# A change to a kernel

A Trainium2 kernel in raw Bass. Each change is traced through the code before it is run; then its result is given, and at the end why.

## The inputs

From the reference program:

~~~python
D_MODEL = 1024
BATCH = 1
SEQ = 256
DEPTH = 2
PLE_DIM = 256
D_FF = 2816
LN_EPS = 1e-5
DEEPNORM_ALPHA = (2 * DEPTH) ** 0.25
DEEPNORM_BETA = (8 * DEPTH) ** -0.25
MACARON_W = 0.5
RW_HEADS = 8
RW_HEAD = 64
RW_WIDTH = RW_HEADS * RW_HEAD
RW_DECAY_LORA = 64
RW_AAA_LORA = 64
RW_GATE_LORA = 160
RW_GN_EPS = 1e-5 * RW_HEAD
GLA_HEADS = 4
GLA_DK = 64
GLA_DV = 128
GLA_GATE_LORA = 16
GLA_GATE_NORM = 16.0
GLA_CHUNK = 64
GDN_HEADS = 4
GDN_DK = 128
GDN_DV = 128
GDN_CONV = 4
GDN_CHUNK = 64
HEAD_NORM_EPS = 1e-6
L2_EPS = 1e-6
N_BRANCH = 3
BRANCH_WIDTH = 512
RW_SPLITS = (RW_WIDTH, RW_WIDTH, RW_WIDTH, RW_DECAY_LORA, RW_AAA_LORA, RW_GATE_LORA)
GLA_SPLITS = (GLA_HEADS * GLA_DK, GLA_HEADS * GLA_DK, GLA_HEADS * GLA_DV, GLA_GATE_LORA, GLA_HEADS * GLA_DV)
GDN_QKV = GDN_HEADS * (2 * GDN_DK + GDN_DV)
GDN_SPLITS = (GDN_QKV, GDN_HEADS, GDN_HEADS, GDN_HEADS * GDN_DV)
RW_IN = sum(RW_SPLITS)
D_IN = sum(GROUP_SPLITS)
GRID_W = 64
CTX_LEN = 256
N_MIXERS = 2
def setup_inputs(seed=0):
    out = dict(first_inputs(seed))
    for name, value in second_inputs(seed + 1).items():
        if name != "x":
            out[name + "_2"] = value
    return out
def setup_inputs(seed=0):
    import zlib
    import numpy as np
    out = dict(_drawn_inputs(seed))
    spreads = {}
    factors = {'rw_w2': 8.0,
     'rw_a0': 8.0,
     'rw_a2': 3.638,
     'rw_k_k': 8.0,
     'rw_k_a': 8.0,
     'rw_r_k': 3.361,
     'rw_gn_g': 8.0,
     'rw_gn_b': 8.0,
     'gla_gk_w2': 8.0,
     'gla_norm_g': 8.0,
     'gdn_a_log': 3.57,
     'gdn_norm_g': 8.0,
     'ctx_2': 2.802,
     'norm_mix_w_2': 3.761,
     'attn_q_norm_2': 8.0,
     'attn_k_norm_2': 8.0,
     'hgrn_out_norm_2': 6.819,
     'norm_ffn_w_2': 3.311}
    for name, (base, spread) in spreads.items():
        noise = np.random.default_rng([zlib.crc32(name.encode()), seed]).standard_normal(out[name].shape)
        drawn = base * np.exp(spread * noise) if base else spread * noise
        out[name] = jnp.asarray(drawn.astype(out[name].dtype))
    for name, factor in factors.items():
        out[name] = (out[name] * factor).astype(out[name].dtype)
    return out
~~~

## The kernel

This version passes the check below. Parts that the changes do not touch are left out, as marked.

~~~python
from contextlib import ExitStack
import numpy as np
import concourse.bass as bass
from concourse import mybir
F32 = mybir.dt.float32
U32 = mybir.dt.uint32
ACT = mybir.ActivationFunctionType
ALU = mybir.AluOpType
AX = mybir.AxisListType
P = 128
D = 1024
KT = D // P
SEQ = 256
CTX = 256
DEPTH = 2
# ... lines 16 to 18 left out
ALPHA = (2 * DEPTH) ** 0.25
C = 64
LEVELS = [1, 2, 4, 8, 16, 32]
RING = 3
# ... lines 23 to 31 left out
        self.wait_ge, self.sem_inc = eng.wait_ge, eng.sem_inc
    def up(self, sem, n=1):
        self.raised[sem.name] = self.raised.get(sem.name, 0) + n
        return n
    def sent(self, sem):
        return self.raised[sem.name]
    def due(self, sem, n=1):
        self.seen[sem.name] = self.seen.get(sem.name, 0) + n
        return self.seen[sem.name]
class Banks:
    def __init__(self, banks, filled, freed):
        self.banks, self.filled, self.freed = banks, filled, freed
# ... lines 44 to 49 left out
    def next_filled(self):
        return self.taken + 1
    def filled_bank(self):
        self.taken += 1
        return self.banks[(self.taken - 1) % len(self.banks)]
# ... lines 55 to 82 left out
def two_blocks(nc, a, out):
    ctx = ExitStack()
    with ctx:
# ... lines 86 to 92 left out
        act_bank_filled = sem("act_bank_filled")
        act_bank_freed = sem("act_bank_freed")
        act_step = sem("act_step")
# ... lines 96 to 116 left out
        ctx_landed = sem("ctx_landed")
# ... lines 118 to 177 left out
        ple_ready = sem("ple_ready")
# ... lines 179 to 234 left out
        to_act = Banks(psum[4:], act_bank_filled, act_bank_freed)
# ... lines 236 to 238 left out
        xT = sb("xT", [P, KT, 512])
# ... lines 240 to 284 left out
        def sp_program(eng):
            sp = Side(eng)
            blocks = [0]
            def load(*parts):
                n = blocks[0]
                eng.wait_ge(block_used, sp.due(block_used))
                for k0, c0, src in parts:
                    kk, w = src.shape[1], src.shape[2]
                    if k0 is None:
                        dst = ring[:, n % RING].rearrange("p k n -> p (k n)")[:, 0:kk * w].rearrange(
                            "p (k n) -> p k n", n=w)
                    else:
                        dst = ring[:, n % RING, k0:k0 + kk, c0:c0 + w]
                    eng.dma_start(dst, src).then_inc(block_landed[n % RING], 16)
# ... lines 299 to 356 left out
        class Tensor(Side):
# ... lines 358 to 376 left out
            def used(self):
                self.to_release += 1
# ... lines 379 to 411 left out
        def pe_tok(pe, blk, banks, c0, w, lhs, tts=(0, 1), K=KT, start=True, last=True, opened=None):
            if opened is None:
                opened = []
                for _ in tts:
                    pe.wait_ge(banks.freed, banks.next_free())
                    opened.append(banks.free_bank())
            for tt, bank in zip(tts, opened):
                for k in range(K):
                    mm = pe.mm(bank[:, 0:w], lhs(k, tt), blk[:, k, c0:c0 + w], start and k == 0, last and k == K - 1)
                    if k == 0:
                        pe.release(mm)
                    if last and k == K - 1:
                        mm.then_inc(banks.filled, 1)
            return opened
        def x_lhs(k, tt):
# ... lines 427 to 473 left out
        def passes_before(f):
            return before(f, lambda x: x.streams)
# ... lines 476 to 481 left out
        def pe_ffn7(pe, between, in_down=None):
# ... lines 483 to 489 left out
            for b in range(11):
                between(b)
# ... lines 492 to 524 left out
                pe.used()
            for half in range(2 * w.streams):
# ... lines 527 to 534 left out
                for j, (p0, p1) in enumerate(GROUPS):
                    if half and in_down:
                        in_down(j)
# ... lines 538 to 564 left out
                    pe.used()
            pe.wait_ge(down_read, 2 * passes_before(f) + 2 * w.streams - 1)
        def act_ffn7(act, between, in_down=None, between_streams=None):
# ... lines 568 to 571 left out
            def keep(i, bank):
                ins = e.copy(w.s[:, i], bank[:, 0:w.T])
                ins.then_inc(products_kept, act.up(products_kept))
                act.wait_ge(products_kept, act.sent(products_kept))
            for b in range(11):
                between(b)
# ... lines 578 to 591 left out
            for half in range(2 * w.streams):
                h = 2 * passes_before(f) + half
                if half and in_down:
                    in_down()
# ... lines 596 to 600 left out
                e.copy(w.kept[:, 0], banks[0][:, 0:256]).then_inc(down_kept, act.up(down_kept))
                act.wait_ge(down_kept, act.sent(down_kept))
                act.wait_ge(down_products, 7 * h + 4)
                e.copy(w.kept[:, 1], banks[3][:, 0:256]).then_inc(down_kept, act.up(down_kept))
# ... lines 605 to 631 left out
        def dve_ffn7(dve, apply, early_rows=None, in_down=None):
# ... lines 633 to 650 left out
            for b in range(11):
# ... lines 652 to 666 left out
                if b < 2 and early_rows:
                    early_rows(b)
                if b >= 4 and (w.streams == 1 or b < 8):
                    hidden_sum(0, b // 4 - 1, b % 4)
            if w.streams == 1:
# ... lines 672 to 674 left out
            if w.streams > 1:
# ... lines 676 to 680 left out
            last = 2 * w.streams - 1
            for half in range(2 * w.streams):
                s, h = half // 2, 2 * passes_before(f) + half
                t0 = 11 + 3 * half
                more = half % 2 and half < last
# ... lines 686 to 691 left out
                if half < last:
# ... lines 693 to 697 left out
                if half and in_down:
                    in_down()
# ... lines 700 to 723 left out
                if half < last:
                    dve_T(dve, f, t0 + 4)
        def act_turn_x(act, tts):
            for tt, _ in tts:
                for q in range(2):
                    act.wait_ge(to_act.filled, to_act.next_filled())
                    bank = to_act.filled_bank()
                    ins = act.e.copy(xT[:, 4 * q:4 * q + 4, tt * P:(tt + 1) * P],
# ... lines 732 to 736 left out
        def dve_residual_norm(dve, scale, gated=None, early=None):
            v = nc.vector
            for half in range(2):
# ... lines 740 to 751 left out
                if early and half == 0:
                    early()
# ... lines 754 to 798 left out
        def dve_layer_norm(dve, l, n, scale, gated=None, early=None):
            dve.wait_ge(ln_landed, dve.due(ln_landed, 32))
# ... lines 801 to 810 stand in the diff
            ins = nc.vector.tensor_scalar(xtok[:, tt], xtok[:, tt], ALPHA, None, ALU.mult)
            ins.then_inc(dve_step, dve.up(dve_step))
            dve.wait_ge(dve_step, dve.sent(dve_step))
        def act_std(act, n=2):
            for _ in range(n):
# ... lines 816 to 822 left out
        def act_ln_turn(act, l, n, tt, qs, between=None):
            for q in qs:
                act.wait_ge(to_act.filled, to_act.next_filled())
                bank = to_act.filled_bank()
                for k in range(4):
                    g, b = ln_gb(l, n, 4 * q + k)
                    ins = act.e.activation(xT[:, 4 * q + k, tt * P:(tt + 1) * P], bank[:, k * P:(k + 1) * P], ACT.Identity,
# ... lines 830 to 833 left out
                    if between and q == 0 and k == 2:
                        between()
# ... lines 836 to 839 left out
        def dve_ln_turn(dve, l, n, tt, q):
            dve.wait_ge(to_dve.filled, to_dve.next_filled())
            bank = to_dve.filled_bank()
            for k in range(4):
                g, b = ln_gb(l, n, 4 * q + k)
                ins = nc.vector.tensor_scalar(xT[:, 4 * q + k, tt * P:(tt + 1) * P], bank[:, k * P:(k + 1) * P], g, b,
                                              ALU.mult, ALU.add)
                done = to_dve.freed if k == 3 else dve_step
# ... lines 848 to 860 stand in the diff
                act.sem_inc(ffn_x_ready, act.up(ffn_x_ready))
            for _ in range(products - 1):
                act_ada_turn(act)
# ... lines 864 to 874 stand in the diff
                pe_ada_product(pe)
            if products:
                pe_ada_turn(pe)
            pe.wait_ge(xT_dve_ready, pe.due(xT_dve_ready))
# ... lines 879 to 903 left out
        def gate_at(tt, half):
            k = 4 * tt + 2 * half
            return xT[:, k:k + 2, SEQ:512]
# ... lines 907 to 974 left out
        def pe_mix(pe, l):
# ... lines 976 to 983 left out
            pe.used()
            for _ in range(3):
                blk = pe.block()
                pe_T(pe, blk, to_dve, 0, [P] * 4)
                pe.used()
# ... lines 989 to 1007 left out
            pe.used()
# ... lines 1009 to 1015 left out
            pe_tok(pe, blk, to_act, 0, 512, x_lhs)
            pe.used()
            blk = pe.block()
            pe_tok(pe, blk, to_act, 0, 512, x_lhs)
            pe.used()
            blk = pe.block(2)
            pe_T(pe, blk, to_act, 0, [16])
            pe_tok(pe, blk, to_act, 16, 8, x_lhs)
            pe.used()
            for _ in range(3):
                blk = pe.block()
                pe_T(pe, blk, to_act, 0, [P] * 4)
                pe.used()
# ... lines 1029 to 1039 left out
        def pe_tok_steps(pe, blk, bank, tt, k0, k1):
            for k in range(k0, k1):
                mm = pe.mm(bank[:], x_lhs(k, tt), blk[:, k], k == 0, k == KT - 1)
# ... lines 1043 to 1046 left out
        def pe_gates(pe, half):
            blk = pe.block()
            pe_tok(pe, blk, to_act, 0, 512, x_lhs)
            pe.used()
        def act_gate(act, half, tt):
# ... lines 1052 to 1057 left out
            act.e.activation(gate_at(tt, half), bank[:].rearrange("p (a b) -> p a b", a=2),
                             ACT.Sigmoid).then_inc(to_act.freed, act.up(to_act.freed))
# ... lines 1060 to 1065 left out
        def pe_branch(pe):
# ... lines 1067 to 1077 left out
            for half in range(2):
                pe_tok(pe, wide4, to_dve, half * 512, 512, lambda k, tt: brT[:, k, tt * P:(tt + 1) * P], K=4)
            pe.used()
# ... lines 1081 to 1109 left out
        def pe_merged(pe):
# ... lines 1111 to 1121 left out
            for half in range(2):
                blk = pe.block()
                pe_tok(pe, blk, to_dve, 0, 512, x_lhs)
                pe.used()
        def act_merged(act):
            for tt in range(2):
                for q in range(2):
                    act.wait_ge(to_act.filled, to_act.next_filled())
                    bank = to_act.filled_bank()
                    ins = act.e.copy(xT[:, 4 * q:4 * q + 4, tt * P:(tt + 1) * P],
# ... lines 1132 to 1151 left out
        def act_mix(act, l):
            act_rwkv_inputs(act)
            act_rwkv_exps(act)
            for g in range(2):
                act.wait_ge(to_act.filled, to_act.next_filled())
                bank = to_act.filled_bank()
                ins = act.e.activation(gla_qk[:, 2 * g:2 * g + 2], bank[:].rearrange("p (a b) -> p a b", a=2),
                                                        ACT.Identity, scale=0.125 if g == 0 else 1.0)
# ... lines 1160 to 1164 left out
            for tt in range(2):
                act.wait_ge(to_act.filled, to_act.next_filled())
                bank = to_act.filled_bank()
                act.e.copy(gla_v[:, tt], bank[:]).then_inc(to_act.freed, act.up(to_act.freed))
# ... lines 1169 to 1176 left out
            act.e.copy(gla_lo[0:16, :], bank[0:16, 0:SEQ]).then_inc(to_act.freed, act.up(to_act.freed))
            act.wait_ge(to_act.freed, act.sent(to_act.freed))
            act.sem_inc(gla_in_ready, act.up(gla_in_ready))
            for tt in range(2):
                act.wait_ge(to_act.filled, to_act.next_filled())
                bank = to_act.filled_bank()
                act.e.copy(gdn_ab[:, tt], bank[:, 0:8]).then_inc(to_act.freed, act.up(to_act.freed))
# ... lines 1184 to 1190 left out
            for g in range(6):
                act.wait_ge(to_act.filled, to_act.next_filled())
                bank = to_act.filled_bank()
                ins = act.e.copy(gdn_T[:, 2 * g:2 * g + 2], bank[:].rearrange("p (a b) -> p a b", a=2))
# ... lines 1195 to 1204 left out
        def act_rwkv_inputs(act):
# ... lines 1206 to 1209 left out
            act.e.activation(loT[:, 1], loT[:, 1], ACT.Sigmoid).then_inc(act_step, act.up(act_step))
            act.wait_ge(act_step, act.sent(act_step))
            act.e.activation(loT[0:32, 2], loT[0:32, 2], ACT.Sigmoid).then_inc(lora_in_ready, act.up(lora_in_ready))
            act.wait_ge(lora_in_ready, act.sent(lora_in_ready))
            for dst, col, ready in ((sw, W0, sw_ready), (bT, A0, a_ready)):
# ... lines 1215 to 1228 left out
            for tt in range(2):
                act.wait_ge(to_act.filled, to_act.next_filled())
                bank = to_act.filled_bank()
                act.e.copy(g_tok[:, tt], bank[:]).then_inc(to_act.freed, act.up(to_act.freed))
# ... lines 1233 to 1268 left out
        def dve_rwkv(dve):
            v = nc.vector
            for dst, r0 in ((AR[:, 0:1], 64), (AR[:, 1:2], 0), (AR[:, 2:3], 64), (AR[:, 3:4], 0)):
                v.memset(dst[r0:r0 + 64], 0.0).then_inc(dve_step, dve.up(dve_step))
# ... lines 1273 to 1894 left out
        def act_gdn(act):
            e = act.e
            act.wait_ge(softplus_in_ready, act.due(softplus_in_ready))
            e.copy(dspread[0:8], ident[0:8, 0:8].unsqueeze(2).broadcast_to([8, 8, P])).then_inc(act_step, act.up(act_step))
# ... lines 1899 to 1905 left out
            e.activation(two4(beta_s), gdn_ab[:, :, 4:8], ACT.Sigmoid).then_inc(beta_ready, act.up(beta_ready))
# ... lines 1907 to 1934 left out
        def conv_slot(t):
            return xT[:, t % 8, SEQ:512]
# ... lines 1937 to 1963 left out
        def dve_gdn(dve):
# ... lines 1965 to 1987 left out
            for dst, src in ((datt, g_s), (dAT, beta_s)):
                ins = v.tensor_copy(dst[:].rearrange("p t h n -> p (t h) n"), src.unsqueeze(2).broadcast_to([P, 8, C]))
# ... lines 1990 to 2004 left out
            for dst in (dG, dbeta):
                dve.wait_ge(to_dve.filled, to_dve.next_filled())
                bank = to_dve.filled_bank()
                ins = v.tensor_copy(dst[:].rearrange("p t h n -> p (t h n)"), bank[:])
# ... lines 2009 to 2125 left out
        def pe_gdn(pe):
# ... lines 2127 to 2149 left out
            pe_tok(pe, gate_block, to_act, 0, 512, x_lhs, (0,))
# ... lines 2151 to 2175 left out
            pe_tok(pe, gate_block, to_act, 0, 512, x_lhs, (1,))
            pe.used()
# ... lines 2178 to 2219 left out
            pe.used()
            pe.wait_ge(state_ready, pe.due(state_ready))
        p_tok = xT[:, 0:2, SEQ:512]
        pl = Bump(11 * 512 + 33 * P)
        p_T = pl(2, SEQ)
        p_proj = pl(2, 2, 512)
# ... lines 2226 to 2232 stand in the diff
            for k in range(2):
                for tt in range(2):
                    o = k * SEQ + tt * P
# ... lines 2236 to 2247 stand in the diff
                    between_halves()
# ... lines 2249 to 2272 stand in the diff
                dve.wait_ge(ple_ready, dve.due(ple_ready))
                ins = v.tensor_tensor(p_gate[:, half, tt], p_gate[:, half, tt], p_proj[:, half, tt], ALU.mult)
                ins.then_inc(dve_step, dve.up(dve_step))
                dve.wait_ge(dve_step, dve.sent(dve_step))
                v.tensor_tensor(x, x, p_gate[:, half, tt], ALU.add).then_inc(dve_step, dve.up(dve_step))
# ... lines 2278 to 2287 left out
        SH1, SC1, GT1, SH2, SC2, GT2 = range(6)
# ... lines 2289 to 2295 left out
        def pe_ada_product(pe, home=False):
# ... lines 2297 to 2311 left out
            if not home:
                pe.used()
# ... lines 2314 to 2319 left out
        def ffn_ada(marks, product, turn):
            def between(b):
                if b - 1 in marks:
                    turn()
                if b in marks:
                    product()
            return between
        def act_ada_product(act, home=False):
            act.wait_ge(to_act.filled, to_act.next_filled())
            bank = to_act.filled_bank()
            act.e.copy(ada_rows[:, act.ada_rows % 2], bank[:, 0:P]).then_inc(to_act.freed, act.up(to_act.freed))
# ... lines 2331 to 2335 left out
        def act_ada_turn(act):
# ... lines 2337 to 2339 left out
            ins = act.e.copy(modp[:, 8 * n:8 * n + 8].rearrange("p (j s) -> p j s", s=2),
# ... lines 2341 to 2355 left out
        def act_turn_c(act):
            ins = act.e.activation(c_wide[:], cst[:, 0:2 * P].rearrange("p (k m) -> p k m", k=KT), ACT.Identity, scale=0.0)
# ... lines 2358 to 2367 left out
            act.e.copy(ln_cols, bank[:, 0:P]).then_inc(to_act.freed, act.up(to_act.freed))
# ... lines 2369 to 2376 left out
        def pe_norm_mod(pe, streams, homes=None):
            for s in streams:
                pe.wait_ge(xn_ready, pe.due(xn_ready))
                for q in range(4):
                    pe.wait_ge(to_act.freed, to_act.next_free())
                    bank = to_act.free_bank()
                    for j in range(2):
                        for tt in range(2):
                            kt = 2 * q + j
                            o = j * SEQ + tt * P
                            mm = pe.turn(bank[:, o:o + P], (homes or xn)[s][:, tt, kt * P:(kt + 1) * P])
                            if j and tt:
                                mm.then_inc(to_act.filled, 1)
        def act_norm_mod(act, l, which, streams):
            act_norm_std(act, streams)
            act_norm_evict(act, l, which, streams)
        def act_norm_std(act, streams):
            act_prepare_sqrt(act)
            for s in streams:
# ... lines 2396 to 2399 left out
        def act_norm_evict(act, l, which, streams):
            for s in streams:
                for q in range(4):
                    act.wait_ge(to_act.filled, to_act.next_filled())
                    bank = to_act.filled_bank()
                    for j in range(2):
                        kt = 2 * q + j
                        sh = mod[:, l, (SH1, SH2)[which] * KT + kt, s:s + 1]
                        ins = act.e.activation(xT[:, kt, s * SEQ:(s + 1) * SEQ], bank[:, j * SEQ:(j + 1) * SEQ],
                                               ACT.Identity, scale=Amod[:, l, which, kt, s:s + 1], bias=sh)
                        if j:
                            ins.then_inc(to_act.freed, act.up(to_act.freed))
                            act.wait_ge(to_act.freed, act.sent(to_act.freed))
                        else:
                            ins.then_inc(act_step, act.up(act_step))
                            act.wait_ge(act_step, act.sent(act_step))
            act.sem_inc(xT_ready, act.up(xT_ready))
# ... lines 2417 to 2430 left out
        def dve_norm_tile(dve, s, tt, homes=None):
# ... lines 2432 to 2437 left out
        def dve_norm_mod(dve, streams):
            for s in streams:
                for tt in range(2):
# ... lines 2441 to 2446 stand in the diff
            for i, (s, q) in enumerate(gate_groups(streams)):
                k0 = which * KT + 4 * q
                ins = nc.vector.tensor_tensor(
                    diag[:, i].rearrange("p (k n) -> p k n", k=4), ident.unsqueeze(1).broadcast_to([P, 4, P]),
                    mod[:, l, k0:k0 + 4, s:s + 1].broadcast_to([P, 4, P]), ALU.mult)
                ins.then_inc(diag_ready, dve.up(diag_ready))
# ... lines 2453 to 2458 stand in the diff
                ins = nc.vector.tensor_copy(lnp[:, s, q * 512:(q + 1) * 512], bank[:])
                ins.then_inc(to_dve.freed, dve.up(to_dve.freed))
                dve.wait_ge(to_dve.freed, dve.sent(to_dve.freed))
        def act_gate_rows(act, streams):
            for s, q in gate_groups(streams):
                act.wait_ge(to_act.filled, to_act.next_filled())
                bank = to_act.filled_bank()
                ins = act.e.copy(lnp[:, s, q * 512:(q + 1) * 512], bank[:])
# ... lines 2467 to 2487 left out
        def pe_gate_rows(pe, streams, diag, banks=to_dve):
            for i in range(2 * len(streams)):
# ... lines 2490 to 2494 left out
        def dve_gated_residual(dve, streams, tmp, early=None):
            v = nc.vector
            for half in range(2):
                if half and early:
                    early()
                c_ = slice(half * 512, (half + 1) * 512)
                for s in streams:
# ... lines 2502 to 2518 left out
        QKH = 20
        oT = t(8, 512)
        qk_tok = t(4, QKH * 64)
# ... lines 2522 to 2528 stand in the diff
        rope_t = Pb[:].rearrange("p a b c -> p (a b c)")
        qkn = at(t.o + QKH * 64, 2, 64)
        am = at(t.o + QKH * 64 + P, 64)
        adiag = at(t.o + QKH * 64 + P + 64, 4, 512)
        QKV_ORDER = (2, 3, 0, 1)
        def pe_attention(pe):
            pe.wait_ge(xT_ready, pe.due(xT_ready))
            blks = []
            for n in range(5):
# ... lines 2538 to 2546 stand in the diff
                    continue
                if n == 1:
                    pe_gate_rows(pe, (0, 1), adiag)
                    pe.wait_ge(xT_ready, pe.due(xT_ready))
                pe.wait_ge(qk_tile_ready, pe.due(qk_tile_ready))
                for src in (qk_tok[:, QKV_ORDER[n - 1]], kz[:].rearrange("p a b -> p (a b)")):
                    for q in range(2):
                        pe.wait_ge(to_act.freed, to_act.next_free())
                        bank = to_act.free_bank()
                        for k in range(4):
                            o = (4 * q + k) * P
                            mm = pe.turn(bank[:, k * P:(k + 1) * P], src[:, o:o + P])
                            if k == 0:
# ... lines 2560 to 2565 stand in the diff
            def scores(u):
                h, s = units[u]
                kvp = 2 * (h // 4) + h % 2
                if s == 0:
                    for qt in range(2):
# ... lines 2571 to 2573 left out
                        mm = pe.mm(bank[:], qT[:, h // 2, qt * P:(qt + 1) * P], kTz[:, kvp])
                        mm.then_inc(to_act.filled, 1)
                else:
# ... lines 2577 to 2579 left out
                    for qt in range(2):
                        mm = pe.mm(bank[:, qt * SEQ:(qt + 1) * SEQ], qT[:, h // 2, SEQ + qt * P:SEQ + (qt + 1) * P],
# ... lines 2582 to 2599 left out
            def weigh(u):
# ... lines 2601 to 2606 left out
                for k in range(nk):
                    tt = k if s == 0 else 2 + k
                    mm = pe.mm(bank[64 * par:64 * par + 64, 0:SEQ], av_tok[:, tt, (h // 4) * 64:(h // 4 + 1) * 64],
# ... lines 2610 to 2620 left out
            for half in range(2):
                blk = pe.block()
                pe_tok(pe, blk, to_dve, 0, 512, lambda k, tt: oT[:, k, tt * P:(tt + 1) * P], (0, 1, 2, 3))
                pe.used()
# ... lines 2625 to 2627 left out
        def act_attention(act):
            e = act.e
            for n in range(5):
                if n < 4:
                    tt = QKV_ORDER[n]
                    for half in range(2):
                        act.wait_ge(to_act.filled, to_act.next_filled())
                        bank = to_act.filled_bank()
                        ins = e.copy(qk_tok[:, tt, half * 512:(half + 1) * 512], bank[:])
                        ins.then_inc(to_act.freed, act.up(to_act.freed))
# ... lines 2638 to 2646 stand in the diff
                    act_norm_evict(act, 0, 0, (0,))
                else:
                    t0 = QKV_ORDER[n - 1] * P
                    for dst in (qT, kTz):
                        for q in range(2):
                            act.wait_ge(to_act.filled, to_act.next_filled())
                            bank = to_act.filled_bank()
                            ins = e.copy(dst[:, 4 * q:4 * q + 4, t0:t0 + P],
                                         bank[:].rearrange("p (k t) -> p k t", k=4))
                            ins.then_inc(to_act.freed, act.up(to_act.freed))
                            act.wait_ge(to_act.freed, act.sent(to_act.freed))
                    act.sem_inc(qk_tile_turned, act.up(qk_tile_turned))
                if n < 4:
# ... lines 2660 to 2665 stand in the diff
                h, s = units[u]
                act.wait_ge(max_ready, act.due(max_ready))
                if s == 0:
# ... lines 2669 to 2691 left out
            def keep_PT(u):
                h, s = units[u]
                for k0 in range(0, 4 if s == 0 else 2, 2):
                    act.wait_ge(to_act.filled, to_act.next_filled())
                    bank = to_act.filled_bank()
                    ins = e.copy(PT[:, u % 2, k0:k0 + 2], bank[:].rearrange("p (k t) -> p k t", k=2))
# ... lines 2698 to 2703 left out
                if u >= 1:
                    keep_PT(u - 1)
        def dve_attention(dve):
# ... lines 2707 to 2713 stand in the diff
                x = qk_tok[:, tt].rearrange("p (h n) -> p h n", n=64)
                sq3 = asq.rearrange("p (h n) -> p h n", n=64)
# ... lines 2716 to 2734 left out
                if tt < 2:
                    x5 = qk_tok[:, tt].rearrange("p (h x e n) -> p h x e n", x=2, e=2, n=16)
# ... lines 2737 to 2756 left out
                if tt != QKV_ORDER[0]:
                    dve.wait_ge(qk_tile_turned, dve.due(qk_tile_turned))
                kzv = kz[:].rearrange("p (g r) n -> p g r n", r=2)
                for par in range(2):
                    ins = v.tensor_copy(kzv[:, :, par, 64 * par:64 * par + 64], x[:, 16:20])
# ... lines 2762 to 2767 stand in the diff
            def maxes(u):
                h, s = units[u]
# ... lines 2770 to 2802 left out
            def keep_o(u):
# ... lines 2804 to 2808 left out
                ins = v.tensor_copy(oT[r_, h // 2, s * SEQ:(s + 1) * SEQ], bank[r_, 0:SEQ])
# ... lines 2810 to 2844 left out
        h_gates = xT[:, :, SEQ:512]
# ... lines 2846 to 2854 left out
        def pe_hgrn(pe):
            pe.wait_ge(xT_ready, pe.due(xT_ready))
            def forget(gate_rows=None):
                for b in range(2):
                    blk = pe.block()
                    pe_T(pe, blk, to_act, 0, [P] * 4, 512)
                    pe.used()
# ... lines 2862 to 2878 left out
            def late_unit(u):
                if u % 2 == 0:
                    late[0] = pe.block()
                pe_tok(pe, late[0], to_act, 0, 512, x_lhs, (u % 2,))
                if u % 2:
                    pe.used()
            forget(lambda: pe_gate_rows(pe, (0,), hdiag))
            for _ in range(2):
                blk = pe.block()
                pe_tok(pe, blk, to_act, 0, 512, x_lhs, (2, 3))
                pe.used()
            first_state(0, hv_ctx)
            forget()
            for _ in range(2):
                blk = pe.block()
                pe_T(pe, blk, to_act, 0, [P] * 4)
                pe.used()
# ... lines 2896 to 2956 left out
            for half in range(2):
                blk = pe.block()
                pe_tok(pe, blk, to_dve, 0, 512, x_lhs)
                pe.used()
# ... lines 2961 to 2970 left out
        def act_hgrn(act):
            e = act.e
            def evict(dst, f=None):
                act.wait_ge(to_act.filled, to_act.next_filled())
                bank = to_act.filled_bank()
                src = bank[:] if len(dst.shape) == 2 else bank[:].rearrange("p (a t) -> p a t", a=2)
                ins = e.activation(dst, src, f) if f else e.copy(dst, src)
                ins.then_inc(to_act.freed, act.up(to_act.freed))
                act.wait_ge(to_act.freed, act.sent(to_act.freed))
            def forget(back):
                for k in range(KT):
                    evict(hz[back][:, :, k], ACT.Sigmoid)
# ... lines 2983 to 3041 left out
            e.activation(h_gates, h_gates, ACT.Sigmoid).then_inc(act_step, act.up(act_step))
# ... lines 3043 to 3045 left out
            for _ in range(2):
                act_head_std(act)
            for tt in range(2):
                for q in range(2):
                    act.wait_ge(to_act.filled, to_act.next_filled())
                    bank = to_act.filled_bank()
                    ins = e.copy(xT[:, 4 * q:4 * q + 4, tt * P:(tt + 1) * P],
# ... lines 3053 to 3062 left out
        def dve_hgrn(dve):
            v = nc.vector
            dve_gate_rows(dve, 1, GT1, (0,), hdiag)
# ... lines 3066 to 3072 left out
            def keep_state(dst):
                for b in range(2):
                    dve.wait_ge(to_dve.filled, to_dve.next_filled())
                    bank = to_dve.filled_bank()
                    step(v.tensor_copy(dst[:, 4 * b:4 * b + 4], bank[:].rearrange("p (h n) -> p h n", h=4)), to_dve.freed)
# ... lines 3078 to 3128 left out
            for l, h in enumerate(LEVELS):
                for back in (1, 0):
                    dve.wait_ge(decay_ready, dve.due(decay_ready))
                    for i, (dst, src) in enumerate(((hQ, hq), (hK, hk[back]))):
                        step(v.tensor_tensor(halves(dst, h, not back)[i], halves(src, h, not back)[i],
# ... lines 3134 to 3188 left out
        def second_loads(load, wide, ffn):
            wide(a["attn_w_qkv_2"][0], 0, 1536)
            wide(a["attn_w_o_2"][0], 0, D)
            ffn(a["ffn_w_in_2"][0], 0, a["ffn_w_in_2"][0], D_FF, a["ffn_w_out_2"][0], streams=2)
# ... lines 3193 to 3208 left out
        def act_parameters(act):
# ... lines 3210 to 3212 left out
            act.e.copy(cols[:], bank[:, 0:P]).then_inc(act_step, act.up(act_step))
            act.wait_ge(act_step, act.sent(act_step))
            act.e.copy(lbc[:, 0:16], bank[:, P:P + 16]).then_inc(to_act.freed, act.up(to_act.freed))
# ... lines 3216 to 3220 left out
        def second_pe(pe):
            pe_attention(pe)
            pe_norm_mod(pe, (0, 1))
            pe_ffn7(pe, gate_rows_at(lambda: pe_gate_rows(pe, (0, 1), diag, to_act)))
            pe_norm_mod(pe, (0, 1), xn_wide)
            pe_hgrn(pe)
            pe_norm_mod(pe, (0,))
            pe_ffn7(pe, gate_rows_at(lambda: pe_gate_rows(pe, (0,), diag7, to_act)))
        def second_act(act):
# ... lines 3230 to 3235 left out
            act_norm_evict(act, 1, 0, (0, 1))
# ... lines 3237 to 3242 left out
        def dve_parameters(dve):
            v = nc.vector
            dve.wait_ge(ada_ready, dve.due(ada_ready))
            dve.wait_ge(parameter_cols_ready, dve.due(parameter_cols_ready))
            for l in range(DEPTH):
                b = cols[:, ADA_B + 48 * l:ADA_B + 48 * (l + 1)].unsqueeze(2).broadcast_to([P, 48, 2])
                v.tensor_tensor(mod[:, l], mod[:, l], b, ALU.add).then_inc(dve_step, dve.up(dve_step))
                dve.wait_ge(dve_step, dve.sent(dve_step))
                for w_, (part, col) in enumerate(((SC1, MIX_W), (SC2, FFN_W))):
                    nw = cols[:, col + KT * l:col + KT * (l + 1)].unsqueeze(2).broadcast_to([P, KT, 2])
                    ins = (v.scalar_tensor_tensor(out=Amod[:, l, w_], in0=mod[:, l, part * KT:(part + 1) * KT], scalar=1.0,
                                                        in1=nw, op0=ALU.add, op1=ALU.mult))
                    ins.then_inc(dve_step, dve.up(dve_step))
                    dve.wait_ge(dve_step, dve.sent(dve_step))
            m_ = lbc[:, 16:24]
            v.tensor_tensor(m_, lbc[:, 0:8], lbc[:, 8:16], ALU.max).then_inc(dve_step, dve.up(dve_step))
            dve.wait_ge(dve_step, dve.sent(dve_step))
            v.tensor_tensor(lbc[:, 0:8], lbc[:, 0:8], m_, ALU.subtract).then_inc(dve_step, dve.up(dve_step))
            dve.wait_ge(dve_step, dve.sent(dve_step))
            ins = v.tensor_tensor(lbc[:, 8:16], lbc[:, 8:16], m_, ALU.subtract)
            ins.then_inc(lb_max_ready, dve.up(lb_max_ready))
            dve.wait_ge(lb_max_ready, dve.sent(lb_max_ready))
            dve.wait_ge(lb_exp_ready, dve.due(lb_exp_ready))
            v.tensor_tensor(m_, lbc[:, 0:8], lbc[:, 8:16], ALU.add).then_inc(dve_step, dve.up(dve_step))
            dve.wait_ge(dve_step, dve.sent(dve_step))
            v.reciprocal(m_, m_).then_inc(dve_step, dve.up(dve_step))
            dve.wait_ge(dve_step, dve.sent(dve_step))
            v.tensor_tensor(lbc[:, 24:32], lbc[:, 0:8], m_, ALU.mult).then_inc(dve_step, dve.up(dve_step))
            dve.wait_ge(dve_step, dve.sent(dve_step))
            v.tensor_tensor(lbc[:, 16:24], lbc[:, 8:16], m_, ALU.mult).then_inc(dve_step, dve.up(dve_step))
            dve.wait_ge(dve_step, dve.sent(dve_step))
            ins = v.tensor_tensor(lbc[:, 16:24], lbc[:, 16:24], lbc[:, 24:32], ALU.add)
            ins.then_inc(dve_step, dve.up(dve_step))
            dve.wait_ge(dve_step, dve.sent(dve_step))
            v.tensor_tensor(lb, lbc[:, 16:24], lbc[:, 24:32], ALU.subtract).then_inc(dve_step, dve.up(dve_step))
            dve.wait_ge(dve_step, dve.sent(dve_step))
            v.tensor_scalar(omlb, lb, -1.0, 1.0, ALU.mult, ALU.add).then_inc(dve_step, dve.up(dve_step))
            dve.wait_ge(dve_step, dve.sent(dve_step))
        def second_dve(dve):
            v = nc.vector
            dve_norm_mod(dve, (0,))
            dve_attention(dve)
            dve_x_sums(dve)
            dve_ffn7(dve, ffn_gated_residual(dve, gtmp_wide, xn_wide),
                     lambda b: None if b else dve_gate_diagonals(dve, 0, GT2, (0, 1), diag))
# ... lines 3288 to 3290 left out
            dve_ffn7(dve, ffn_gated_residual(dve, gtmp7), lambda b: None if b else dve_gate_diagonals(dve, 1, GT2, (0,), diag7))
# ... lines 3292 to 3298 left out
        def pool_second_inputs(pool):
# ... lines 3300 to 3308 left out
            e.dma_start(ctok[:], a["ctx_2"][0].rearrange("(t p) d -> p t d", p=P)).then_inc(ctx_landed, 16)
# ... lines 3310 to 3321 left out
        def first_pe(pe):
# ... lines 3323 to 3326 left out
            for l in range(DEPTH):
                last = l == DEPTH - 1
                pe_ffn7(pe, ada[0])
                pe_transition(pe, l, 0)
# ... lines 3331 to 3339 stand in the diff
            act_turn_x(act, X2)
            act.sem_inc(ffn_x_ready, act.up(ffn_x_ready))
            ada = [ffn_ada(marks, lambda: act_ada_product(act, True), lambda: act_ada_turn(act)) for marks in IN_FFN]
            for l in range(DEPTH):
                last = l == DEPTH - 1
                act_ffn7(act, ada[0])
                act_transition(act, l, 0)
# ... lines 3347 to 3357 stand in the diff
            act_std(act)
        def first_dve(dve):
# ... lines 3360 to 3362 left out
            rows_after = lambda tt: dve_scale_x(dve, tt)
            dve_T(dve, 0, 0)
            for l in range(DEPTH):
                last = l == DEPTH - 1
                dve_x_sums(dve)
                dve_ffn_layer_norm(dve, l, 0, rows_after)
                rows_after = lambda tt: dve_ln_rows(dve, ALPHA, (tt,))
# ... lines 3370 to 3379 stand in the diff
        def first_pool(pool):
            e = pool.e
# ... lines 3382 to 3399 left out
        def _(eng):
            sp_program(eng)
        @block.tensor
        def _(eng):
            pe_program(eng)
        @block.scalar
        def _(eng):
# ... lines 3407 to 3414 left out
        def _(eng):
# ... lines 3416 to 3422 left out
        def _(eng):
# ... lines 3424 to 3444 left out
~~~

## The check

Each version is built for the chip and then run in the instruction-level simulator with its race detector on. The run must end, and the outputs must be finite and agree with the reference within bounds. A version can fail by a data race, a semaphore race, a deadlock, NaN or inf, wrong values, a read of memory that it has not written, or a refusal by the build. The simulator fills memory that was never written with NaN and refuses most reads of bytes that still belong to an earlier tile.

## Change 1, to the kernel above

~~~diff
--- before.py
+++ after.py
@@ -801,10 +801,12 @@
             dve_residual_norm(dve, scale, gated, early)
             if (l, n) != (DEPTH - 1, 3):
                 dve_ln_turn(dve, l, n, 1, 1)
-        def dve_ffn_layer_norm(dve, l, n, early_rows, in_down=None):
+        def dve_ffn_layer_norm(dve, l, n, early_rows, in_down=None, between=None):
             dve_ffn7(dve, ffn_residual(dve, 0.5), early_rows, in_down)
             dve.wait_ge(ln_landed, dve.due(ln_landed, 32))
             dve_ln_turn(dve, l, n, 1, 1)
+            if between:
+                between()
             dve_ln_rows(dve, ALPHA)
         def dve_scale_x(dve, tt):
             dve.wait_ge(x_turned, dve.due(x_turned))
@@ -848,13 +850,17 @@
                 ins.then_inc(done, dve.up(done))
                 dve.wait_ge(done, dve.sent(done))
             dve.sem_inc(xT_dve_ready, dve.up(xT_dve_ready))
-        def act_transition(act, l, n):
+        def act_transition(act, l, n, early=None, middle=None):
             act_prepare_sqrt(act)
             act_std(act, 1)
+            if early:
+                early()
             act_ln_turn(act, l, n, 0, (0, 1), lambda: act_std(act, 1))
             products = IN_TRANSITION[l][n]
             if products:
                 act_ada_product(act)
+            if middle:
+                middle()
             act_ln_turn(act, l, n, 1, (0,))
             act.sem_inc(xT_ready, act.up(xT_ready))
             if n % 2:
@@ -864,11 +870,15 @@
                 act_ada_product(act)
             if products:
                 act_ada_turn(act)
-        def pe_transition(pe, l, n):
+        def pe_transition(pe, l, n, early=None, middle=None):
+            if early:
+                early()
             pe_turn_x(pe, X2[:1], (to_act, to_act))
             products = IN_TRANSITION[l][n]
             if products:
                 pe_ada_product(pe)
+            if middle:
+                middle()
             pe_turn_x(pe, X2[1:], (to_act, to_dve))
             for _ in range(products - 1):
                 pe_ada_turn(pe)
@@ -2226,7 +2236,7 @@
         p_gate = pl(2, 2, 512)
         def pool_ple(pool, l):
             pool.e.dma_start(p_tok[:], a["p"][l, 0].rearrange("(t p) d -> p t d", p=P)).then_inc(p_landed, 16)
-        def pe_ple(pe, between_halves=None):
+        def pe_ple_turn(pe):
             pe.wait_ge(p_landed, pe.due(p_landed, 16))
             pe.wait_ge(to_act.freed, to_act.next_free())
             bank = to_act.free_bank()
@@ -2236,12 +2246,14 @@
                     mm = pe.turn(bank[:, o:o + P], p_tok[:, tt, k * P:(k + 1) * P])
                     if k and tt:
                         mm.then_inc(to_act.filled, 1)
+        def pe_ple_projection(pe):
             pe.wait_ge(p_T_ready, pe.due(p_T_ready))
             blk = pe.block()
             wide2 = blk.rearrange("p k n -> p (k n)").rearrange("p (k n) -> p k n", n=D)
             for half in range(2):
                 pe_tok(pe, wide2, to_act, half * 512, 512, lambda k, tt: p_T[:, k, tt * P:(tt + 1) * P], K=2)
             pe.used()
+        def pe_ple_gate(pe, between_halves=None):
             pe.wait_ge(xT_ready, pe.due(xT_ready))
             for half in range(2):
                 if half and between_halves:
@@ -2249,24 +2261,29 @@
                 blk = pe.block()
                 pe_tok(pe, blk, to_act, 0, 512, x_lhs)
                 pe.used()
-        def act_ple(act, between_halves=None):
+        def act_ple_turn(act):
             act.wait_ge(to_act.filled, to_act.next_filled())
             bank = to_act.filled_bank()
             ins = act.e.copy(p_T[:], bank[:].rearrange("p (k t) -> p k t", k=2))
             ins.then_inc(to_act.freed, act.up(to_act.freed))
             act.wait_ge(to_act.freed, act.sent(to_act.freed))
             act.sem_inc(p_T_ready, act.up(p_T_ready))
-            for dst, f in ((p_proj, ACT.Identity), (p_gate, ACT.Sigmoid)):
-                for half in range(2):
-                    if half and f == ACT.Sigmoid and between_halves:
-                        between_halves()
-                    for tt in range(2):
-                        act.wait_ge(to_act.filled, to_act.next_filled())
-                        bank = to_act.filled_bank()
-                        act.e.activation(dst[:, half, tt], bank[:], f).then_inc(to_act.freed, act.up(to_act.freed))
-                        act.wait_ge(to_act.freed, act.sent(to_act.freed))
-                        if f == ACT.Sigmoid:
-                            act.sem_inc(ple_ready, act.up(ple_ready))
+        def act_ple_keep(act, dst, f, half):
+            for tt in range(2):
+                act.wait_ge(to_act.filled, to_act.next_filled())
+                bank = to_act.filled_bank()
+                act.e.activation(dst[:, half, tt], bank[:], f).then_inc(to_act.freed, act.up(to_act.freed))
+                act.wait_ge(to_act.freed, act.sent(to_act.freed))
+                if f == ACT.Sigmoid:
+                    act.sem_inc(ple_ready, act.up(ple_ready))
+        def act_ple_projection(act):
+            for half in range(2):
+                act_ple_keep(act, p_proj, ACT.Identity, half)
+        def act_ple_gate(act, between_halves=None):
+            for half in range(2):
+                if half and between_halves:
+                    between_halves()
+                act_ple_keep(act, p_gate, ACT.Sigmoid, half)
         def dve_ple(dve):
             v = nc.vector
             def gated(half, tt, x):
@@ -2441,6 +2458,9 @@
                     for half in range(2):
                         dve_half_stats(dve, stream_tok[s][:, tt, 512 * half:512 * half + 512], 2 * s + tt, half)
                     dve_norm_tile(dve, s, tt)
+        def dve_context_norm(dve):
+            dve.wait_ge(ctx_landed, dve.due(ctx_landed, 16))
+            dve_norm_mod(dve, (1,))
         def gate_groups(streams):
             return [(s, q) for s in streams for q in range(2)]
         def dve_gate_diagonals(dve, l, which, streams, diag):
@@ -2453,6 +2473,8 @@
                 dve.wait_ge(diag_ready, dve.sent(diag_ready))
         def dve_gate_rows(dve, l, which, streams, diag):
             dve_gate_diagonals(dve, l, which, streams, diag)
+            dve_keep_gate_rows(dve, streams)
+        def dve_keep_gate_rows(dve, streams):
             for s, q in gate_groups(streams):
                 dve.wait_ge(to_dve.filled, to_dve.next_filled())
                 bank = to_dve.filled_bank()
@@ -2522,7 +2544,7 @@
         av_tok = t(4, 256)
         kz = t(8, P)
         kTz = t(8, 512)
-        qT = xT
+        qT = oT
         Pb = t(2, 2, 512)
         PT = t(2, 4, SEQ)
         asq = at(t.o, QKH * 64)
@@ -2538,9 +2560,9 @@
                 for b in range(3 if n < 4 else 0):
                     if n == 0:
                         blks.append(pe.block())
-                    pe_tok(pe, blks[b], to_act, 0, 512, x_lhs, (QKV_ORDER[n],))
+                    pe_tok(pe, blks[b], to_act, 0, 512 if b < 2 else 256, x_lhs, (QKV_ORDER[n],))
                 if n == 3:
-                    for _ in range(3):
+                    for _ in range(2):
                         pe.used()
                 if n == 0:
                     pe_norm_mod(pe, (0,))
@@ -2560,6 +2582,10 @@
                                 pe.release(mm)
                             if k == 3:
                                 mm.then_inc(to_act.filled, 1)
+                if n == 3:
+                    for tt in range(4):
+                        pe_tok(pe, blks[2], to_act, 256, 256, x_lhs, (tt,))
+                    pe.used()
             pe.wait_ge(qkT_ready, pe.due(qkT_ready))
             units = attention_units()
             score_banks.clear()
@@ -2638,9 +2664,7 @@
                         act.wait_ge(to_act.freed, act.sent(to_act.freed))
                     act.wait_ge(to_act.filled, to_act.next_filled())
                     bank = to_act.filled_bank()
-                    e.copy(qk_tok[:, tt, 1024:1280], bank[:, 0:256]).then_inc(act_step, act.up(act_step))
-                    act.wait_ge(act_step, act.sent(act_step))
-                    e.copy(av_tok[:, tt], bank[:, 256:512]).then_inc(to_act.freed, act.up(to_act.freed))
+                    e.copy(qk_tok[:, tt, 1024:1280], bank[:, 0:256]).then_inc(to_act.freed, act.up(to_act.freed))
                     act.wait_ge(to_act.freed, act.sent(to_act.freed))
                     act.sem_inc(qkv_ready, act.up(qkv_ready))
                 if n == 0:
@@ -2660,6 +2684,12 @@
                     act.wait_ge(qk_var_ready, act.due(qk_var_ready))
                     e.activation(am[:, 0:20], am[:, 0:20], ACT.Sqrt).then_inc(qk_std_ready, act.up(qk_std_ready))
                     act.wait_ge(qk_std_ready, act.sent(qk_std_ready))
+                if n == 3:
+                    for tt in range(4):
+                        act.wait_ge(to_act.filled, to_act.next_filled())
+                        bank = to_act.filled_bank()
+                        e.copy(av_tok[:, tt], bank[:, 0:256]).then_inc(to_act.freed, act.up(to_act.freed))
+                        act.wait_ge(to_act.freed, act.sent(to_act.freed))
             act.sem_inc(qkT_ready, act.up(qkT_ready))
             units = attention_units()
             def exps(u):
@@ -2707,7 +2737,7 @@
             v = nc.vector
             v.memset(kz[:], 0.0).then_inc(dve_step, dve.up(dve_step))
             dve.wait_ge(dve_step, dve.sent(dve_step))
-            dve_gate_rows(dve, 0, GT1, (0, 1), adiag)
+            dve_gate_diagonals(dve, 0, GT1, (0, 1), adiag)
             dve.wait_ge(qk_norm_landed, dve.due(qk_norm_landed, 32))
             for tt in QKV_ORDER:
                 dve.wait_ge(qkv_ready, dve.due(qkv_ready))
@@ -2762,6 +2792,8 @@
                     ins.then_inc(dve_step, dve.up(dve_step))
                     dve.wait_ge(dve_step, dve.sent(dve_step))
                 dve.sem_inc(qk_tile_ready, dve.up(qk_tile_ready))
+                if tt == QKV_ORDER[0]:
+                    dve_keep_gate_rows(dve, (0, 1))
             dve.wait_ge(qk_tile_turned, dve.due(qk_tile_turned))
             units = attention_units()
             banks = list(score_banks)
@@ -3331,9 +3363,14 @@
                 pe_mix(pe, l)
                 pe_transition(pe, l, 1)
                 pe_ffn7(pe, ada[1], (lambda j: pe_parameters(pe, j)) if last else None)
-                pe_transition(pe, l, 2)
-                pe_ple(pe, (lambda: pe_norm_mod(pe, (1,))) if last else None)
-                if not last:
+                if last:
+                    pe_transition(pe, l, 2, lambda: pe_ple_turn(pe), lambda: pe_ple_projection(pe))
+                    pe_ple_gate(pe, lambda: pe_norm_mod(pe, (1,)))
+                else:
+                    pe_transition(pe, l, 2)
+                    pe_ple_turn(pe)
+                    pe_ple_projection(pe)
+                    pe_ple_gate(pe)
                     pe_transition(pe, l, 3)
         def first_act(act):
             act_turn_c(act)
@@ -3347,11 +3384,15 @@
                 act_mix(act, l)
                 act_transition(act, l, 1)
                 act_ffn7(act, ada[1], (lambda: act_parameters(act)) if last else None)
-                act_transition(act, l, 2)
                 if last:
+                    act_transition(act, l, 2, lambda: act_ple_turn(act), lambda: act_ple_projection(act))
                     act_norm_std(act, (1,))
-                act_ple(act, (lambda: act_norm_evict(act, 0, 0, (1,))) if last else None)
-                if not last:
+                    act_ple_gate(act, lambda: act_norm_evict(act, 0, 0, (1,)))
+                else:
+                    act_transition(act, l, 2)
+                    act_ple_turn(act)
+                    act_ple_projection(act)
+                    act_ple_gate(act)
                     act_transition(act, l, 3)
             act.sem_inc(ln_cols_used, act.up(ln_cols_used))
             act_prepare_sqrt(act)
@@ -3370,10 +3411,10 @@
                 dve_mix(dve, l)
                 dve_layer_norm(dve, l, 1, 1.0, early=lambda: dve_T(dve, dve.ffns, 0))
                 dve_x_sums(dve)
-                dve_ffn_layer_norm(dve, l, 2, rows_after, (lambda: dve_parameters(dve)) if last else None)
                 if last:
-                    dve.wait_ge(ctx_landed, dve.due(ctx_landed, 16))
-                    dve_norm_mod(dve, (1,))
+                    dve_ffn_layer_norm(dve, l, 2, rows_after, lambda: dve_parameters(dve), lambda: dve_context_norm(dve))
+                else:
+                    dve_ffn_layer_norm(dve, l, 2, rows_after)
                 dve_layer_norm(dve, l, 3, 1.0, dve_ple(dve), None if last else lambda: dve_T(dve, dve.ffns, 0))
                 if last:
                     dve_ln_rows(dve, 1.0)
~~~

### Trace

1. The hunks in order.
   - `dve_ffn_layer_norm` gains `between`, called after `dve_ln_turn(dve, l, n, 1, 1)`.
   - `act_transition` and `pe_transition` gain `early` and `middle`.
   - The PLE functions are cut into turn, projection and gate (`to_act`, `p_T`, `p_proj`, `p_gate`, one ring block plus two).
   - `dve_context_norm` is new. `dve_keep_gate_rows` is split off.
   - `qT` moves from `xT` to `oT`.
   - The third QKV block is used as 256 K columns per tile, then 256 V columns for four tiles at n = 3. `pe.used()` goes from 3 to 2 plus 1.
   - ACT evicts K into `qk_tok`, and later V into `av_tok`.
   - The attention gate rows are kept after the first tile.
   - The drivers use the hooks in the last layer only.

2. Bank order in the last transition 2. PE fills `to_act` with one p-turn bank (early), two banks for token tile 0, four projection banks (middle), then one bank for tile 1; q = 1 of tile 1 goes to `to_dve`. ACT runs `act_std(act, 1)`, `act_ple_turn` (1), `act_ln_turn(..., 0, (0, 1))` (2), `act_ple_projection` (2 halves × 2 tiles = 4), and `act_ln_turn(..., 1, (0,))` (1). The sequences 1, 2, 4, 1 agree. `psum[4:]` has four banks, so for its bank the PE's eighth fill waits only for frees that ACT makes in the same order.

3. Can the projection cycle with the norm? PE waits on `p_T_ready`, which ACT raises in `early` before turning tile 0. The `act_std` inside tile 0's turn needs DVE statistics of tile 1, and these precede DVE's wait for the `to_dve` bank. PE then reaches `pe_turn_x(pe, X2[1:], ...)`, DVE's `dve_ln_turn` passes, and `between` runs. No edge points back.

4. Does the ring block order change? SP's program is untouched. If `products` were 2 or more in the last transition 2, the PLE block would be taken before later ada blocks. `dve_parameters` runs in the preceding FFN's down phase and opens with `dve.wait_ge(ada_ready, ...)`, adding biases to all of `mod` for both layers. Ada products therefore end before this transition, and the block order stays.

5. `dve_context_norm` now precedes `dve_ln_rows(dve, ALPHA)`. It waits on `ctx_landed` for 16 and uses statistics slots 2 and 3 (`2 * s + tt`, s = 1). ACT answers with `act_norm_std(act, (1,))` directly after the transition, before the gate evictions; PE's norm turn comes between gate halves, where `act_norm_evict` also stands. With both orders following the old pattern, the standard deviations are matched. The `dve_ln_rows` body is left out.

6. Is `p_tok` in place for the earlier turn? `pe.wait_ge(p_landed, pe.due(p_landed, 16))` moves with the read. The pool's condition for issuing that DMA is left out, as is the FFN arena that `p_T` at `11 * 512 + 33 * P` must avoid. ACT's write of `p_T` follows PE's turn and tile 0's `act_std`, while DVE may still be finishing tile 1. Printed lines show no overlap. The later overwrite of `xT[..., SEQ:512]` by `act_norm_evict` follows the p-turn through `to_act.filled`.

7. Attention n = 0 to 4 on `to_act`. For n = 0 PE fills Q, Q, K of tile 2, then four norm banks; ACT takes two halves, K, then `act_norm_evict`. For n = 1, 2: three token banks, then four turn banks. For n = 3: three token banks (tile 1), four turn banks (tile 0), four V banks; ACT takes 3, then 4, then waits on `qk_var_ready`, then 4. For n = 4: four turn banks. All match. ACT's variance wait before V depends on DVE, which needs `qkv_ready` and `qk_tile_turned`, both already raised by ACT; PE's wait for V banks lies outside that chain.

8. V's operands. `blks[2]` covers columns 1024 to 1535, so `c0 = 256, w = 256` is V and the first 256 are K. `av_tok[:, tt]` takes `bank[:, 0:256]`, as written. All four stores precede `act.sem_inc(qkT_ready, ...)`, which PE awaits before any `weigh`. V reads `xT` for all four tiles after three tiles' `qT` turns, and with `qT = oT` those turns no longer overwrite it.

9. Ring release. Two `used()` calls after tile 1's products are released one each on the `pe.release(mm)` of the next two turn banks; `blks[2]` stays held until `used()` after V, and n = 4's first turn releases it. The Trainium skill's TensorE page says MATMULs start and complete in program order, so a release on a later matmul covers the earlier reads. Counts remain three.

10. Gate rows. DVE writes diagonals, handles tile 2, raises `qk_tile_ready`, then waits on `to_dve.filled`. PE at n = 1 calls `pe_gate_rows(pe, (0, 1), adiag)` before waiting on `qk_tile_ready`, needing only `diag_ready` and free `to_dve` banks. Four groups fill and are kept in order. `adiag` starts at `t.o + 1472`; `asq` ends at +1280, `qkn` at +1408, `am` at +1472, so processing tile 2 meanwhile leaves it intact.

11. `qT = oT`: does `keep_o` destroy queries? It writes `oT[r_, h // 2, s * SEQ:...]`, the 64 rows of head h. `scores` reads all 128 rows of `qT[:, h // 2]`, so the pair's other head reads rows that may have become output. Its keys are `kTz[:, 2 * (h // 4) + h % 2]`; `kz` is zeroed and filled only at `64 * par`, so the foreign rows meet zeros. Finite output values contribute nothing, whichever comes first.

12. Is that read ordered against the write? For the same head and stream, `weigh(u)` uses the probabilities, so `keep_o(u)` follows `scores(u)`. For the partner head, ACT's printed body runs `exps(u)` before `keep_PT(u - 1)`. Hence `scores(u + 1)` precedes `weigh(u)` and `keep_o(u)`. If paired heads are adjacent in `units` this closes; if the streams alternate within a head, the partner is u + 2 and PE would have to run `scores(u + 2)` before `weigh(u)`. `attention_units` and the PE loop are left out, so this stays open. No failure follows from printed lines.

13. First bytes of `oT`: ACT writes them from n = 1, after DVE has raised `qk_tile_ready` and thus left the preceding PLE and norm work. PE's read of `xn[0]` is earlier in its queue and is evicted before these writes. The output projection reads `oT` after the last `keep_o`.

14. Weighing. Bank orders, block counts and semaphore chains agree throughout. The riskiest new access is `keep_o` writing rows that the partner head's `scores` reads; zeros in `kTz` close the values, and `exps(u)` before `keep_PT(u - 1)` closes the order for adjacent pairs. A data race there is the main remaining possibility, with the early `p_T` write second. The forecast is a pass.

Verdict before the run: it passes the check (chance of passing: 64 in 100).

### Result

The version passed the check. It also gave the right result on a Trainium2 chip.

## Why change 1 passed

A near version failed with a data race:

~~~text
RaceCondition: Single-core race (core 0)
WRITE(xT) without proper synchronization with prior op READ(xT) which is PE instruction #8213, but this WRITE is only synchronized with PE instructions through #8200.
Prior Instruction I-10399 :  PE Matmult out=[dt.float32@bank4_set:[[512, 128], [1, 256]]] in=[dt.float32@ring_set+10496:[[12288, 128], [1, 256]], dt.float32@xT_set+2048:[[4096, 128], [1, 128]]] start_tensor_calc=False stop_tensor_calc=False tile_size=(128, 128) tile_position=(0, 0) 
[cut]
~~~

From that version to this one:

~~~diff
--- before.py
+++ after.py
@@ -2545,5 +2545,5 @@
         kz = t(8, P)
         kTz = t(8, 512)
-        qT = xT
+        qT = oT
         Pb = t(2, 2, 512)
         PT = t(2, 4, SEQ)
~~~

The change moves V to the end of n = 3: `pe_tok(pe, blks[2], to_act, 256, 256, x_lhs, (tt,))` for all four tiles, reading `xT`. By then the query turns of tiles 2, 3 and 0 have been issued, and ACT stores each through `e.copy(dst[:, 4 * q:4 * q + 4, t0:t0 + P], ...)` with `dst` being `qT`, then `kTz`. What keeps this right is `qT = oT`: the stores no longer touch `xT`.

The near version differs only in `qT = xT`. Its message names a read at `ring_set+10496`, which is 2 × 4096 + 4 × 512 + 256: slot 2, k = 4, column 256, so a V product. The other operand, `xT_set+2048`, is k = 4, tile 0. The writer is not named; it is likely ACT's store of tile 0's queries, q = 1 (k 4 to 7). If the instruction numbers count only matmuls, #8200 is the last turn of that bank and #8213 the fifth V product, 13 later.

That store waits only for its own filled bank, so nothing orders it after the V read. This rule comes from the message and the code. Beyond the race, V for tiles 2 and 3 would have read turned queries (not run separately). In the passing parent, V came out of the same 512-column product as K, before its tile's queries were stored.

The trace in hindsight. Step 8 decided it: V reads `xT` after three tiles' turns, and "with `qT = oT` those turns no longer overwrite it".

Step 12 is false in "ACT's printed body runs `exps(u)` before `keep_PT(u - 1)`": only `if u >= 1:` with `keep_PT(u - 1)` is printed, and the lines just before it are left out. Step 14 repeats that as a closing reason, and ranks `keep_o` against the partner head's `scores` as riskiest, while the near version broke at the V read.

The pass shows no race reported there, nor at `p_T` in step 6, which rested on an unseen arena and DMA condition. Steps 4, 5 and 13 also leaned on left-out lines: who raises `ada_ready`, the body of `dve_ln_rows`, and what `oT` overlays.

To carry over. When a product is moved later past evictions that reuse its input buffer, as V past the query turns here, check every store into that buffer between the old and the new place, and whether the destination was moved elsewhere.
